# A change to a kernel

A Trainium2 kernel in raw Bass. Each change is traced through the code before it is run; then its result is given, and at the end why.

## The inputs

From the reference program:

~~~python
D_MODEL = 1024
BATCH = 1
SEQ = 512
DEPTH = 1
CHUNK = 64
EPS = 1e-6
N_BRANCH = 2
CONV_DIM = D_MODEL
CONV_WIDTH = 3
SSM_EXPAND = 2
D_SSM = SSM_EXPAND * D_MODEL
SSM_HEAD_DIM = 64
SSM_HEADS = D_SSM // SSM_HEAD_DIM
SSM_GROUPS = 8
SSM_STATE = 128
SSM_CONV_WIDTH = 4
SSM_CONV_DIM = D_SSM + 2 * SSM_GROUPS * SSM_STATE
DT_MIN = 1e-3
DT_MAX = 1e-1
D_FF = 4 * D_MODEL
N_MOD = 6
N_HEADS_A = 8
HEAD_DIM_A = 64
N_IDX_HEADS = 16
IDX_DIM = 64
TOPK_MAX = 256
N_HEADS_B = 8
QK_NOPE_DIM = 64
QK_ROPE_DIM = 32
V_DIM_B = 64
Q_LORA = 384
KV_LORA = 256
D_MIX = N_HEADS_A * HEAD_DIM_A + N_HEADS_B * V_DIM_B
D_FF_2 = 2816
ROPE_THETA = 10000.0
Q_BLOCK = 128
PROJ_SIZES = (
    N_HEADS_A * HEAD_DIM_A,
    HEAD_DIM_A,
    HEAD_DIM_A,
    N_IDX_HEADS * IDX_DIM,
    IDX_DIM,
    N_IDX_HEADS,
    Q_LORA,
    KV_LORA,
    QK_ROPE_DIM,
)
D_PROJ = sum(PROJ_SIZES)
_drawn_inputs = setup_inputs
def setup_inputs(seed=0):
    out = dict(first_inputs(seed))
    for name, value in second_inputs(seed + 1).items():
        if name != "x":
            out[name + "_2"] = value
    return out
def setup_inputs(seed=0):
    import zlib
    import numpy as np
    out = dict(_drawn_inputs(seed))
    spreads = {}
    factors = {'ssm_conv_b': 8.0,
     'd_skip': 4.972,
     'g_q_lat_2': 5.78,
     'g_kv_lat_2': 3.131,
     'g_ffn2_2': 3.033}
    for name, (base, spread) in spreads.items():
        noise = np.random.default_rng([zlib.crc32(name.encode()), seed]).standard_normal(out[name].shape)
        drawn = base * np.exp(spread * noise) if base else spread * noise
        out[name] = __import__('jax').numpy.asarray(drawn.astype(out[name].dtype))
    for name, factor in factors.items():
        out[name] = (out[name] * factor).astype(out[name].dtype)
    return out
~~~

## The kernel

This version passes the check below. Parts that the changes do not touch are left out, as marked.

~~~python
from contextlib import ExitStack
import numpy as np
import concourse.bass as bass
from concourse import mybir
T = 512
KT = 8
HEADS_A = 8
HEADS_B = 8
IDX_HEADS = 16
TOPK = 128
GROUPS = 8
HID1 = 32
HID2 = 22
PAR = [("b_ada", 48), ("ln1", 8), ("ln2", 8), ("conv_w", 24), ("ssm_w", 128), ("ssm_b", 32),
       ("ssm_norm", 16), ("fnorm", 8), ("gf1", 8), ("gmix", 8), ("gq", 3), ("gkv", 2), ("gf2", 8),
       ("gfin", 8), ("dskip", 16), ("dt_bias", 1), ("a_log", 1)]
PAR_AT = {}
PAR_N = 0
for _name, _n in PAR:
    PAR_AT[_name] = PAR_N
    PAR_N += _n
def cols(start, n=128):
    return list(range(start, start + n))
def units():
    out = []
    def k8(name, cs, k0=0, n=KT):
        out.append([(name, 128 * (k0 + k), cs) for k in range(n)])
    def group(g):
        for i in range(2):
            k8("w_in", cols(7168 + 128 * (2 * g + i)))
        k8("w_in", cols(9216 + 128 * g))
        k8("w_in", cols(10240 + 128 * g))
        for i in range(2):
            k8("w_in", cols(5120 + 128 * (2 * g + i)))
# ... lines 35 to 60 left out
    def ffn(gate, up, down):
        for i in range(HID2):
            k8(gate, cols(128 * i))
            k8(up, cols(128 * i))
        for j in range(8):
            for k0, n in ((0, 8), (8, 8), (16, 6)):
                k8(down, cols(128 * j), k0, n)
# ... lines 68 to 71 left out
    def halves(base, heads, start, dim, step):
        return [sum((cols(base + step * h + start + dim // 2 * n, dim // 2) for h in heads), []) for n in range(2)]
# ... lines 74 to 95 left out
class Lane:
    def __init__(self, sem):
        self.sem, self.n, self.todo = sem, 0, []
    def put(self, what, after=(), mark=True):
        waits = [a for a in after if a is not None]
        if mark:
            self.n += 1
        self.todo.append((what, waits, (self.sem, 1) if mark else None))
        return (self.sem, self.n)
    def dma(self, out, in_, slot, after=()):
        waits = [a for a in after if a is not None]
        slot.n += 16
        self.todo.append((lambda e: e.dma_start(out, in_), waits, (slot.sem, 16)))
        return (slot.sem, slot.n)
    def wait(self, *after):
        self.todo.append((None, [a for a in after if a is not None], None))
    def play(self, eng):
        had = {}
        for what, waits, signal in self.todo:
            for sem, count in waits:
                if had.get(sem, 0) < count:
                    eng.wait_ge(sem, count)
                    had[sem] = count
            if what is not None:
                i = what(eng)
                if signal is not None:
                    i.then_inc(signal[0], signal[1])
class Slot:
    def __init__(self, sem):
        self.sem, self.n = sem, 0
class Split:
    def __init__(self, hi, lo):
        self.hi, self.lo, self.ready = hi, lo, []
def program(nc, d, probe=None, upto=99):
    F, R, I32 = mybir.dt.float32, mybir.dt.float32r, mybir.dt.int32
    ALU, ACT, AX = mybir.AluOpType, mybir.ActivationFunctionType, mybir.AxisListType
    N_UNITS = d["w"].shape[0]
    WIDTH = [len(u[0][2]) for u in units()]
    SIZE = [len(u) * w for u, w in zip(units(), WIDTH)]
    ctx = ExitStack()
    with ctx:
        def sb(name, shape, dt=F):
            return ctx.enter_context(nc.sbuf_tensor(name, shape, dt))
        def sem(name):
            return ctx.enter_context(nc.semaphore(name))
        pe, act, dve, pool, sp = (Lane(sem(n)) for n in ("pe", "act", "dve", "pool", "sp"))
# ... lines 142 to 145 left out
        WORDS = 52304
        RING = 5
        UAT = WORDS - 8192
        RAT = UAT - 2048 * RING
        BASE = nc.sbuf_base
        placed = []
        UAT = WORDS - 8192
        def area(at, n, dt=F):
            assert at + n <= (WORDS if at >= RAT else RAT), (at, n)
            placed.append(nc.alloc_sbuf_tensor_at(f"a{len(placed)}", [128, n], dt, offset=BASE + 4 * at))
            return placed[-1][:, :]
        PS = ctx.enter_context(nc.psum_tensor("PS", [128, 8, 512], F))
        bank = [PS[:, b, :] for b in range(8)]
        def P(name, i, n=1):
            return par[:, PAR_AT[name] + i:PAR_AT[name] + i + n]
        def split_at(at):
            return Split(area(at, 512, R), area(at + 512, 512, R))
        U = [split_at(UAT + 1024 * k) for k in range(KT)]
        def mm(out, lhsT, rhs, start, stop, after=(), mark=False):
            return pe.put(lambda e: e.matmul(out, lhsT, rhs, start=start, stop=stop), after, mark)
        def tr(out, in_, after=(), mark=False, k=128):
            return pe.put(lambda e: e.transpose(out, in_, ident[0:k, 0:k]), after, mark)
        def acti(out, in_, func, after=(), scale=None, bias=None, accum=None):
            kw = {}
            if scale is not None:
                kw["scale"] = scale
            if bias is not None:
                kw["bias"] = bias
            if accum is not None:
                kw["accum_out"] = accum
            return act.put(lambda e: e.activation(out, in_, func, **kw), after)
        def tt(lane, out, a, b, op, after=()):
            return lane.put(lambda e: e.tensor_tensor(out, a, b, op), after)
        def ts(lane, out, a, s1, op0, after=(), s2=None, op1=None):
            if op1 is None:
                return lane.put(lambda e: e.tensor_scalar(out, a, s1, None, op0), after)
            return lane.put(lambda e: e.tensor_scalar(out, a, s1, s2, op0, op1), after)
        def stt(lane, out, a, s, b, op0, op1, after=(), accum=None):
            if accum is None:
                return lane.put(lambda e: e.scalar_tensor_tensor(out, a, s, b, op0, op1), after)
            return lane.put(lambda e: e.scalar_tensor_tensor(out, a, s, b, op0, op1, accum_out=accum),
                            after)
        def memset(lane, out, v, after=()):
            return lane.put(lambda e: e.memset(out, v), after)
        def to_split(s, src, after, free=(), lane=None):
            h = acti(s.hi, src, ACT.Copy, list(after) + list(free))
            lo = tt(lane or dve, s.lo, src, s.hi.bitcast(F), ALU.subtract, [h] + list(after) + list(free))
            s.ready = [h, lo]
            return lo
        W_RAW = [area(RAT + 2048 * i, 1024) for i in range(RING)]
        W_LO = [area(RAT + 2048 * i, 1024, R) for i in range(RING)]
        W_HI = [area(RAT + 2048 * i + 1024, 1024, R) for i in range(RING)]
# ... lines 198 to 201 left out
        def load(u):
            while len(loaded) < min(u + 1, N_UNITS):
                v = len(loaded)
                i, n = v % RING, SIZE[v]
                gone = [used[v - RING]] if v >= RING else []
                loaded.append(sp.dma(W_RAW[i][:, 0:n], d["w"][v, :, 0:n], w_slot[i], gone))
        def need(u):
            while len(split) < min(u + 1, N_UNITS):
                v = len(split)
                i, n = v % RING, SIZE[v]
                h = acti(W_HI[i][:, 0:n], W_RAW[i][:, 0:n], ACT.Copy, [loaded[v]])
                lane = pool if v in to_pool else dve
                lo = tt(lane, W_LO[i][:, 0:n], W_RAW[i][:, 0:n], W_HI[i][:, 0:n].bitcast(F), ALU.subtract, [h])
                split.append([h, lo])
        def ahead():
            u = len(used)
            load(u + RING - 1)
            need({4: 6}.get(u, u + 3))
            return u
# ... lines 221 to 224 left out
        def next_bank():
            b = Gemm.banks[Gemm.turn % len(Gemm.banks)]
            Gemm.turn += 1
            return b
        def cell(u, blk, x, out, first, last, after, mark):
            n = WIDTH[u]
            wh, wl = (w[u % RING][:, n * blk:n * blk + n] for w in (W_HI, W_LO))
            out = out[0:n]
            mm(out, wh, x.hi, first, False, split[u][0:1] + x.ready + list(after))
            mm(out, wh, x.lo, False, False)
            return mm(out, wl, x.hi, False, last, split[u][1:], mark)
        def product(xs, b=None, first=True, last=True):
            u = ahead()
            b = next_bank() if b is None else b
            for k, x in enumerate(xs):
                start, end = first and k == 0, k == len(xs) - 1
                done = cell(u, k, x, bank[b], start, last and end, Gemm.free[b] if start else (), end)
            used.append(done)
            return b, done
        def side(n, xs, bs=None):
            u = ahead() if used else 0
            bs = bs or [next_bank() for _ in range(n)]
            got = [None] * n
            for k, x in enumerate(xs):
                for i in range(n):
                    end = k == KT - 1
                    got[i] = cell(u + i, k, x, bank[bs[i]], k == 0, end,
                                  Gemm.free[bs[i]] if k == 0 else (), end)
            used.extend(got)
            return list(zip(bs, got))
        def rsqrt(x, at, after):
            n = x.shape[-1]
            y, a, b = (small[:, at + i * n:at + (i + 1) * n] for i in range(3))
            t = ts(dve, y.bitcast(I32), x.bitcast(I32), -0.5, ALU.mult, after, 1597463007.0, ALU.add)
            for _ in range(3):
                t = tt(dve, a, y, y, ALU.mult, [t])
                t = stt(dve, b, a, -0.5, x, ALU.mult, ALU.mult, [t])
                t = stt(dve, y, b, 1.5, y, ALU.add, ALU.mult, [t])
            return y, t
        def column_sums(sq, b, after, out, free=()):
            for c in range(4):
                t = tr(bank[b][:, 128 * c:128 * c + 128], sq[:, 128 * c:128 * c + 128],
                       list(after) + list(free), mark=c == 3)
            return dve.put(lambda e: e.tensor_reduce(
                out, bank[b].rearrange("p (a n) -> p a n", a=4), AX.X, ALU.add), [t])
        def broadcast(r, b, after, free=()):
            for c in range(4):
                t = mm(bank[b][:, 128 * c:128 * c + 128], r[:, c:c + 1].broadcast_to([128, 128]), ident[:, :],
                       True, True, list(after) + list(free) + [t_ident], c == 3)
            return t
        one_off = [0]
        def once(lane, out, in_, after=()):
            one_off[0] += 1
            return lane.dma(out, in_, Slot(sem(f"in{one_off[0]}")), after)
        MOD, MODB, G1, G2, DSK, GATE1, TINY, FNG = 0, 48, 96, 104, 112, 128, 136, 200
        X = [area(19456 + 1024 * c, 1024) for c in range(4)]
        TH = [area(24592, 512), area(25104, 512)]
        SILU = area(24592, 1024)
        cB = area(29456, 1024)
        Y2 = [area(30992, 512), area(31504, 512)]
        SQ = [area(32016, 512), area(32528, 512)]
        SQ2 = area(32016, 1024)
        STAGE = [area(1024 * i, 1024) for i in range(16)]
# ... lines 288 to 300 left out
        def mod(m, j, w, t_w, on=None):
            acc = small[:, MOD + 8 * m + j:MOD + 8 * m + j + 1]
            if on is None:
                return stt(dve, w, w, 0.5, cB, ALU.mult, ALU.mult, [t_w, t_c2], accum=acc)
            t = tt(on, w, w, cB, ALU.mult, [t_w, t_c2])
            return acti(w, w, ACT.Copy, [t], scale=0.5, accum=acc)
# ... lines 307 to 309 left out
        t, t1 = None, t_c2
# ... lines 311 to 356 left out
        Y = [split_at(1024 * k) for k in range(KT)]
        PC = [area(8192 + 512 * j, 512) for j in range(8)]
        PSB = [area(12288 + 512 * j, 512) for j in range(8)]
        XS = [[area(16384 + 1024 * i + 512 * n, 512) for n in range(2)] for i in range(2)]
        BT, CT = area(18432, 512), area(18944, 512)
        ABC = [area(19456 + 2048 * i, 2048).rearrange("p (h n) -> p h n", h=4) for i in range(2)]
        XP = [area(23552 + 520 * i, 520) for i in range(2)]
        Z = [area(25616 + 512 * i, 512) for i in range(2)]
        FB = area(26640, 1024).rearrange("p (i n) -> p i n", i=2)
        SO = area(27664, 768)
        XDT = [area(28432 + 512 * i, 512) for i in range(2)]
        XE = [area(29456 + 768 * i, 768) for i in range(2)]
        TMP = area(33040, 384)
        TOK = area(33424, 448).rearrange("p (a h) -> p a h", a=14)
        PAIRS = [(0, 1), (0, 2), (0, 3), (1, 2), (1, 3), (2, 3)]
        t_zero = [memset(pool, XP[i][:, 0:3], 0.0) for i in range(2)]
        t_dsk = ts(dve, small[:, DSK:DSK + 16], P("dskip", 0, 16), 0.5, ALU.mult, [t_par])
        ADA = [area(17408, 1024), area(27664, 1024)]
# ... lines 375 to 377 left out
        def more_ada():
            if len(ada_in) < len(ada_left):
                i = len(ada_in)
                m, j = ada_left[i]
                ada_in.append(sp.dma(ADA[i % 2], d["ada"][8 * m + j], ada_slot[i % 2], ada_sum[i - 2:i - 1] if i > 1 else ()))
                if i == 0:
                    return
            if len(ada_sum) < len(ada_left):
                i = len(ada_sum)
                ada_sum.append(mod(*ada_left[i], ADA[i % 2], ada_in[i], pool if i % 2 and i < 24 else None))
        steps = {}
        def step_sizes(b, t):
            H = 32
            tmp = [area(8192 + 512 * i, 512)[0:H, :] for i in range(16)]
            x, a, u, z, z2, q, p, DT, DA, A, FX = tmp[:11]
            E = area(8192 + 512 * 11, 768)[0:H, :]
# ... lines 394 to 442 left out
            slot = Slot(sem("scr"))
# ... lines 444 to 495 left out
        before = None
# ... lines 497 to 520 left out
        D, O, TT, YD, YO = 3, 4, 5, 6, 7
# ... lines 522 to 531 left out
        def load_abc(g):
            abc_ready[g] = sp.dma(ABC[g % 2].rearrange("p h n -> p (h n)"),
                                  d["scr"][4 * g:4 * g + 4].rearrange("h n -> (h n)").partition_broadcast(128),
                                  abc_slot[g % 2], [steps["scr"]] + free["abc"][g % 2])
        def load_fb(g):
            for r in range(2):
                src = d["scr"][32 + 4 * g + r:32 + 4 * g + 4:2].partition_broadcast(64)
                fb_ready[g] = sp.dma(FB[64 * r:64 * r + 64], src, fb_slot, [steps["scr"]] + free["fb"])
        def decay(g, r):
            e = ABC[g % 2][:, r, :].rearrange("p (a n) -> p a n", a=4)
            neg = TOK[:, 4:8, 4 * g + r].unsqueeze(2).broadcast_to([128, 4, 128])
            t1 = tt(pool, e, e, neg, ALU.subtract, [abc_ready[g], steps["tok"]])
            t2 = pool.put(lambda p: p.affine_select(e, e, [[0, 4], [1, 128]], ALU.is_ge, -1e30, base=0,
                                                    channel_multiplier=-1), [t1])
            yield
            m_ready[g, r] = acti(ABC[g % 2][:, r, :], ABC[g % 2][:, r, :], ACT.Exp, [t2])
        def scan(g):
            B, C, X = BT, CT, XS[g % 2]
# ... lines 550 to 648 left out
            def before():
                next(Late.older, None)
                next(Late.newer, None)
            def after(work=iter(())):
                next(Late.newer, None)
                next(Late.decay, None)
                Late.older, Late.newer = Late.newer, work
# ... lines 656 to 683 left out
        def z_tile(k, i, b, t):
            th = TH[i]
            t1 = acti(th, bank[b], ACT.Tanh, [t] + th_free[i], scale=0.5)
            yield
            z_ready[k] = stt(dve, Z[k], th, 1.0, bank[b], ALU.add, ALU.mult, [t1] + z_free[k])
            Gemm.free[b], th_free[i] = [z_ready[k]], [z_ready[k]]
            yield
# ... lines 691 to 731 left out
        GS = [area(20480 + 512 * j, 512) for j in range(8)]
# ... lines 733 to 738 left out
        for j in range(16):
# ... lines 740 to 757 left out
            if j == 6:
                abc_gone = free["abc"][0] + free["abc"][1]
        u_gone = [t]
        RES = [area(16384 + 512 * j, 512) for j in range(8)]
        gone = xs_free[0] + xs_free[1] + bc_free + abc_gone
        t_r = [once(sp, RES[j], d["x"][j], gone) for j in range(8)]
        MT = [TH[0], TH[1]]
        MX = U
        mt_free = [th_free[0], th_free[1]]
        for j in range(8):
# ... lines 768 to 772 left out
            t3 = tt(dve, m, m, PC[j], ALU.add, [t2, pc_ready[j]])
            mt_free[j % 2] = [to_split(MX[j], m, [t3], u_gone)]
        SQA = [area(26624 + 512 * i, 512) for i in range(2)]
        SQT = [area(27648 + 512 * i, 512) for i in range(2)]
        RB, RB1 = area(28672, 512), area(29184, 512)
        TM = [area(30208 + 512 * i, 512) for i in range(7)]
        HID = [split_at(1024 * i) for i in range(16)] + [split_at(20480 + 1024 * i) for i in range(6)]
# ... lines 780 to 784 left out
        def squares(j, scales):
            out = []
            for n, s in enumerate(scales):
                if j == 0:
                    t = acti(SQA[n], RES[j], ACT.Square, [r_ready[j], t_fng] + sqa_free[n], scale=s)
                else:
                    i = (len(scales) * j + n) % 2
                    t = acti(SQT[i], RES[j], ACT.Square, [r_ready[j], t_fng] + sqt_free[i], scale=s)
                    t = tt(dve, SQA[n], SQA[n], SQT[i], ALU.add, [t, sq_ready[n]])
                    sqt_free[i] = [t]
                out.append(t)
            sq_ready[:] = out
        def feed(j, scale, gone):
            h = acti(U[j].hi, RES[j], ACT.Copy, [r_ready[j], t_fng, t_par] + gone, scale=scale)
            lo = stt(dve, U[j].lo, RES[j], scale, U[j].hi.bitcast(F), ALU.mult, ALU.subtract, [h] + gone)
            U[j].ready = [h, lo]
        sq_ready = [None, None]
        t_fng = tt(dve, small[:, FNG:FNG + 8], P("fnorm", 0, 8), P("gf1", 0, 8), ALU.mult, [t_par])
        def root_mean(out):
            m = small[:, TINY:TINY + 4]
            t = column_sums(SQA[0], 6, [sq_ready[0]], m, Gemm.free[6])
            sqa_free[0] = [t]
            t = ts(dve, m, m, 1 / 1024, ALU.mult, [t], 1e-6, ALU.add)
            r, t = rsqrt(m, TINY + 4, [t])
            yield
            t = broadcast(r, 7, [t], Gemm.free[7])
            t = acti(RB, bank[7], ACT.Copy, [t] + rb_free)
            Gemm.free[6], Gemm.free[7] = [t], [t]
            out.append(t)
# ... lines 814 to 824 left out
        for k in range(KT):
# ... lines 826 to 829 left out
            t4 = ts(dve, un, xn, g, ALU.mult, [t3, t_g2] + tm_free[2 + k % 2], sh, ALU.add)
            tl = tt(pool if k % 2 else dve, U[k].lo, un, U[k].hi.bitcast(F), ALU.subtract, [t4, t_h, t_wo])
            tm_free[k % 2], tm_free[2 + k % 2] = [t_h, t4], [tl]
            U[k].ready = [t_h, tl]
# ... lines 834 to 837 left out
        for half in range(2):
            first = side(2, U) if half == 0 else []
            for i in range(16):
# ... lines 841 to 844 left out
                t2 = tt(dve, TM[k], TM[k], TM[k], ALU.mult, [t1])
                tm_free[k] = [to_split(HID[i], TM[k], [t2], [t_down])]
            t_up = t
            for j in range(8):
# ... lines 849 to 857 left out
        def ffn(chain, got, aside, down_gone, then):
# ... lines 859 to 862 left out
            for i in range(HID2):
# ... lines 864 to 871 left out
                tm_free[th], tm_free[c] = [t4], [t5]
                tm_free[a] = [to_split(HID[i], TM[a], [t5], down_gone)]
                next(aside, None)
            rb_free[:] = [t3]
# ... lines 876 to 903 left out
        def normed_residual():
            for j in range(8):
                r_ready[j] = stt(dve, RES[j], RES[j], P("fnorm", j), RB1, ALU.mult, ALU.mult,
                                 [out1[0], r_ready[j]] + U[j].ready)
                yield
        def then_mix(j, gone):
            feed(j, P("gmix", j), [gone])
            squares(j, [1.0])
        got, out1 = [], []
        t_down = ffn(two_root_means(got), got, normed_residual(), [t_down], then_mix)
        QI = [area(512 * i, 512) for i in range(8)]
        QA = [area(4096 + 512 * i, 512) for i in range(4)]
        KA = [area(6144 + 512 * i, 512) for i in range(2)]
        KI = [area(7168 + 512 * i, 512) for i in range(2)]
        B_AT, B_N = [0, 128, 384, 768], [128, 256, 384, 512]
        ACC = [area(8192 + B_AT[q], B_N[q]) for q in range(4)]
        VA = area(9472, 256).rearrange("p (a n) -> p a n", a=4)
        WI = area(9728, 64).rearrange("p (a n) -> p a n", a=4)
        COS_A, SIN_A, COS_B, SIN_B = (area(9792 + 512 * i, 512) for i in range(4))
        COS_K, SIN_K = area(31232, 512), area(31744, 512)
        CQ = [split_at(11840 + 1024 * i) for i in range(3)]
        KX = [area(14912, 512), area(15424, 512)]
        TRI = area(31744, 512)
        MX8 = area(16064, 24)
        STAT = area(16088, 64)
        CKV = [split_at(20480 + 1024 * i) for i in range(2)]
        V = [area(22528 + 512 * i, 512) for i in range(4)]
        LAT = [area(24576 + 512 * i, 512) for i in range(4)] + [area(32256, 512)]
        PB = [[area(24576 + 1024 * i + 512 * r, 512) for r in range(2)] for i in range(4)]
        TURN = [[area(at + 512 * i, 512) for i in range(4)] for at in (29184, 22528)]
        PT = [[area(29696 + 1024 * i + 512 * r, 512) for r in range(2)] for i in range(2)]
        QH = [area(UAT + 512 * i, 512) for i in range(8)]
        KH = [area(UAT + 4096 + 512 * i, 512) for i in range(8)]
        ATT = [split_at(11840 + 1024 * i) for i in range(4)] + [split_at(1024 * i) for i in range(4)]
        tm_all = sum(tm_free, [])
        hid_gone = [t_down] + tm_all
        t_tab = [once(sp, x, d["tab"][i], hid_gone)
                 for i, x in enumerate((COS_K, SIN_K, COS_A, SIN_A, COS_B, SIN_B))]
        t_pad = [memset(dve, x, 0.0, hid_gone) for x in KA + KI][-1]
        turn_free = [list(tm_all), list(tm_all)]
        turns[0] = 0
        class Rope:
            def __init__(self, cos, sin, ready):
                self.cos, self.sin, self.ready = cos, sin, ready
                self.i = turns[0] % 2
                turns[0] += 1
                self.m = TURN[self.i]
            def x(self, src, after, lane=None):
                f = turn_free[self.i]
                self.a = [tt(lane or dve, self.m[n], src, c, ALU.mult, after + self.ready + f)
                          for n, c in ((0, self.cos), (2, self.sin))]
                return self.a
            def y(self, src, after, lane=None):
                f = turn_free[self.i]
                self.b = [tt(lane or dve, self.m[n], src, c, ALU.mult, after + self.ready + f)
                          for n, c in ((1, self.sin), (3, self.cos))]
                return self.b
            def sums(self, rows, outs, after=(), lane=None):
                m = self.m
                t = [tt(lane or dve, outs[n], m[2 * n][rows], m[2 * n + 1][rows], (ALU.subtract, ALU.add)[n],
                        self.a + self.b + list(after)) for n in range(2)]
                turn_free[self.i] = t
                return t
        got = []
# ... lines 968 to 971 left out
        next(chain, None)
        t_turn = [tt(pool, x, x, RB, ALU.mult, [got[0], t_tab[2 + i]]) for i, x in enumerate((COS_A, SIN_A))]
        t_kx = []
        for i, (b, t) in enumerate(first):
            t_kx.append(tt(dve, KX[i], bank[b], RB, ALU.mult, [t, got[0]] + hid_gone))
            Gemm.free[b] = [t_kx[i]]
        for i in range(2):
            for c in range(4):
                t_m = tr(bank[6 + i][:, 128 * c:128 * c + 128], KX[i][:, 128 * c:128 * c + 128],
                         [t_kx[i]] + Gemm.free[6 + i], c == 3)
            mt = bank[6 + i].rearrange("p (a n) -> p a n", a=4)
            t_va = acti(VA[:, :, 32 * i:32 * i + 32], mt[:, :, 64:96], ACT.Copy, [t_m] + hid_gone)
            if i == 0:
                t_wi = acti(WI, mt[:, :, 112:128], ACT.Copy, [t_m] + hid_gone, scale=2.0 ** -5)
            Gemm.free[6 + i] = [(act.sem, act.n)]
        k_turn = Rope(COS_K, SIN_K, t_tab[0:2])
        k_turn.x(KX[0], [t_kx[0]])
        k_turn.y(KX[1], [t_kx[1]], pool)
        t_kr = k_turn.sums(slice(0, 128), KX, [t_m])
        t_k = []
        for n in range(2):
            for x, at in ((KI, 32), (KA, 0)):
                for r in range(2):
                    t_k.append(acti(x[r][64 * n + 32 * r:64 * n + 32 * r + 32], KX[n][at:at + 32], ACT.Copy,
                                    [t_kr[n], t_pad]))
        def index_scores(i, t_q):
            where = {}
# ... lines 999 to 1007 left out
            for q in (3, 2, 1):
                for r in range(2):
                    w = WI[:, q, 2 * i + r:2 * i + r + 1]
                    if i == 0 and r == 0:
                        t = ts(dve, ACC[q], PSR[q][:, r, :], w, ALU.mult, [where[q], t_wi] + hid_gone)
                    else:
                        t = stt(dve, ACC[q], PSR[q][:, r, :], w, ACC[q], ALU.mult, ALU.add,
                                [where[q], acc_ready[q]])
                    acc_ready[q] = t
                relu_free[q] = [t]
        PSR = {3: area(31232, 1024).rearrange("p (r n) -> p r n", r=2),
               2: area(32256, 768).rearrange("p (r n) -> p r n", r=2),
               1: area(33024, 512).rearrange("p (r n) -> p r n", r=2)}
        relu_free = {q: t_kr for q in (1, 2, 3)}
        idx_free = {3: [], 2: [], 1: []}
        Gemm.banks = [0, 1, 2]
        acc_ready = {}
        waiting = []
        for i in range(8):
            b, t = more.pop(0) if more else product(U)
            if i % 2 == 0:
                turn = Rope(COS_A, SIN_A, t_turn)
                Gemm.free[b] = turn.x(bank[b], [t])
            else:
                Gemm.free[b] = turn.y(bank[b], [t])
                for n in range(2):
                    x = QI[i - 1 + n]
                    waiting.append((i - 1 + n, turn.sums(slice(64 * n, 64 * n + 64), (x[0:64], x[64:128]), hid_gone)))
            if len(waiting) > 2:
                index_scores(*waiting.pop(0))
        def top_keys():
            for q in (1, 2, 3):
                acc_ready[q] = pool.put(lambda e, q=q: e.affine_select(
                    ACC[q], ACC[q], [[-1, B_N[q]]], ALU.is_ge, -1e38, base=128 * q, channel_multiplier=1),
                    [acc_ready[q]])
            t = memset(pool, ACC[0], 0.0, hid_gone)
            acc_ready[0] = pool.put(lambda e: e.affine_select(
                ACC[0], ACC[0], [[-1, 128]], ALU.is_ge, -1e30, base=0, channel_multiplier=1), [t])
            yield
            for n in range(TOPK // 8):
                for q in (1, 2, 3):
                    m = MX8[:, 8 * q - 8:8 * q]
                    t = dve.put(lambda e, m=m, q=q: e.max(m, ACC[q]), [acc_ready[q]])
                    acc_ready[q] = dve.put(lambda e, m=m, q=q: e.match_replace(ACC[q], m, ACC[q], -2e38), [t])
                    yield
            for q in (1, 2, 3):
                acc_ready[q] = ts(dve, ACC[q], ACC[q], -1.5e38, ALU.is_gt, [acc_ready[q]], -1e30, ALU.mult)
            yield
        selecting = top_keys()
        def select(n):
            for _ in range(n):
                next(selecting, None)
        lat_ready = []
        for i in range(5):
            b, t = product(U)
            lat_ready.append(tt(dve, LAT[i], bank[b], RB, ALU.mult, [t] + hid_gone))
            Gemm.free[b] = [lat_ready[i]]
            if waiting:
                index_scores(*waiting.pop(0))
            else:
                select(2)
        def latent_norm(rows, g, n, sq, tiny, b, outs):
            t_s = None
            for x, i in rows:
                dst = SQA[sq] if t_s is None else SQT[sq]
                t = acti(dst, LAT[i], ACT.Square, [lat_ready[i], t_s] + sqa_free[sq] + sqt_free[sq])
                if t_s is not None:
                    t = tt(dve, SQA[sq], SQA[sq], SQT[sq], ALU.add, [t, t_s])
                t_s = t
            m = STAT[:, tiny:tiny + 4]
            yield
            t = column_sums(SQA[sq], b, [t_s], m, Gemm.free[b] + idx_free[2] + idx_free[1])
            sqa_free[sq] = [t]
            t = ts(dve, m, m, 1 / n, ALU.mult, [t], 1e-6, ALU.add)
            r, t = rsqrt(m, TINY + 4 + 16 * sq, [t])
            yield
            t = broadcast(r, b, [t])
            yield
            for x, i in rows:
                t1 = stt(dve, LAT[i], LAT[i], P(g, x), bank[b], ALU.mult, ALU.mult, [t])
                to_split(outs[x], LAT[i], [t1], hid_gone)
            Gemm.free[b] = [t1]
        norms = [latent_norm([(0, 0), (1, 1), (2, 2)], "gq", 384, 0, 0, 6, CQ),
                 latent_norm([(0, 3), (1, 4)], "gkv", 256, 1, 4, 7, CKV)]
        t_qa = []
        for i in range(4):
            b, t = product(U)
            for x in norms:
                next(x, None)
            if i % 2 == 0:
                turn = Rope(COS_A, SIN_A, t_turn)
                Gemm.free[b] = turn.x(bank[b], [t])
            else:
                Gemm.free[b] = turn.y(bank[b], [t])
                for n in range(2):
                    x = QA[i - 1 + n]
                    t_qa.append(turn.sums(slice(64 * n, 64 * n + 64), (x[0:64], x[64:128]), hid_gone))
            select(2)
        u_gone = [(t_in := used[-1])]
        def several(outs):
            u = ahead()
            got = []
            for b, parts in outs:
                for n, (blk, x) in enumerate(parts):
                    t = cell(u, blk, x, bank[b], n == 0, n == len(parts) - 1, Gemm.free[b] if n == 0 else (),
                             n == len(parts) - 1)
                got.append((b, t))
            used.append(t)
            return got
        def half_copy(i, out, src, after):
            if i % 2:
                return dve.put(lambda e: e.tensor_copy(out, src), after)
            return acti(out, src, ACT.Copy, after)
        slot_h = Slot(sem("heads"))
        q_ready, k_ready, v_ready = [[] for _ in range(8)], [[] for _ in range(8)], []
        for h in range(8):
            for n in range(2):
                k_ready[h].append(sp.dma(KH[h][64 + 16 * n:80 + 16 * n], KX[n][96:112], slot_h, t_kr + u_gone))
        for n in range(3):
            outs = [(next_bank(), [(3 * i + k, CQ[k]) for k in range(3)]) for i in range(2)]
            made = several(outs)
            if n == 0:
                turn = Rope(COS_B, SIN_B, t_tab[4:6])
                (b0, t0), (b1, t1) = made
                Gemm.free[b0], Gemm.free[b1] = turn.x(bank[b0], [t0]), turn.y(bank[b1], [t1])
                outs = [turn.m[0], turn.m[2]]
                t = turn.sums(slice(0, 128), outs)
                for h in range(8):
                    for i in range(2):
                        q_ready[h].append(sp.dma(QH[h][64 + 16 * i:80 + 16 * i], outs[i][16 * h:16 * h + 16], slot_h,
                                                 t + u_gone))
            else:
                for i, (b, t) in enumerate(made):
                    for r in range(2):
                        h = 2 * (2 * n - 2 + i) + r
                        t1 = half_copy(i, QH[h][0:64], bank[b][64 * r:64 * r + 64], [t] + u_gone)
                        q_ready[h].append(t1)
                    Gemm.free[b] = [t1]
            select(2)
        outs = [((0, 1, 2, 3)[i], [(2 * i + k, CKV[k]) for k in range(2)]) for i in range(4)]
        Gemm.free[3] = Gemm.free[3] + idx_free[3]
        for i, (b, t) in enumerate(several(outs)):
            for r in range(2):
                t1 = half_copy(i, KH[2 * i + r][0:64], bank[b][64 * r:64 * r + 64], [t] + u_gone)
                k_ready[2 * i + r].append(t1)
            Gemm.free[b] = [t1]
        select(2)
        u = ahead()
        for c in range(4):
            b = 4 + c
            cs = slice(128 * c, 128 * c + 128)
            n = 0
            for k in range(2):
                ws = [w[u % RING][:, 512 * k:512 * k + 512] for w in (W_HI, W_LO)]
                for x, w in ((CKV[k].hi, ws[0]), (CKV[k].lo, ws[0]), (CKV[k].hi, ws[1])):
                    t = mm(bank[b], x[:, cs], w, n == 0, n == 5,
                           split[u] + CKV[k].ready + Gemm.free[b] + idx_free[3] + idx_free[2] + idx_free[1], n == 5)
                    n += 1
            v_ready.append(half_copy(c, V[c], bank[b], [t] + turn_free[0] + turn_free[1]))
            Gemm.free[b] = [v_ready[c]]
        used.append(t)
        select(2)
        heads_in = [(slot_h.sem, slot_h.n)]
        t_tri = memset(pool, TRI, 0.0, relu_free[1] + relu_free[2] + relu_free[3] + heads_in)
        t_tri = pool.put(lambda e: e.affine_select(TRI[:, 384:512], TRI[:, 384:512], [[-1, 128]], ALU.is_ge, -1e30,
                                                   base=0, channel_multiplier=1), [t_tri])
        steps_of = [(t, qs) for t in range(8) for qs in ((3,), (2,), (1, 0))]
        s_free = [list(Gemm.free[b]) for b in range(4)]
        t_free = [list(Gemm.free[b]) for b in (4, 5)]
        out_free = [list(Gemm.free[b]) for b in (6, 7)]
        p_free = [list(heads_in) for _ in range(4)]
        pt_free = [heads_in + relu_free[1] + relu_free[2] + relu_free[3] for _ in range(2)]
        FIG = [[STAT[:, 8 + 12 * i + 4 * n:12 + 12 * i + 4 * n] for n in range(3)] for i in range(4)]
        att_gone = [t_in] + heads_in
        state = {}
        def spans(qs):
            at, out = 0, []
            for q in qs:
                out.append((q, at, at + B_N[q]))
                at += B_N[q]
            return out
        def scores(i):
            t, qs = steps_of[i]
            for r in range(2):
                h, b = (2 * t + r) % 8, 2 * (i % 2) + r
                for q, a, z in spans(qs):
                    rows = slice(128 * q, 128 * q + 128)
                    if t < 4:
                        done = mm(bank[b][:, a:z], QH[h][0:96, rows], KH[h][0:96, 0:B_N[q]], True, True,
                                  heads_in + q_ready[h] + k_ready[h] + s_free[b], q == qs[-1])
                    else:
                        done = mm(bank[b][:, a:z], QA[h // 2][:, rows], KA[r][:, 0:B_N[q]], True, True,
                                  t_qa[h // 2] + t_k + s_free[b], q == qs[-1])
                state["s", i, r] = done
        def masked(i):
# ... lines 1203 to 1205 left out
            for r in range(2):
                b = 2 * (i % 2) + r
                for n, (q, a, z) in enumerate(spans(qs)):
                    m = top[:, 2 * r + n:2 * r + n + 1]
                    mask = TRI[:, 384 - 128 * q:512] if t < 4 else ACC[q]
                    tm = dve.put(lambda e, a=a, z=z, b=b, r=r, m=m, mask=mask: e.tensor_tensor_reduce(
                        PB[i % 4][r][:, a:z], bank[b][:, a:z], mask, 1.0, -3e38, ALU.add, ALU.max, m),
                        [state["s", i, r], t_tri if t < 4 else acc_ready[q]] + p_free[i % 4])
                s_free[b] = [tm]
            n = len(qs)
# ... lines 1216 to 1223 left out
        def normed(i):
# ... lines 1225 to 1227 left out
            x = total[:, 0:4].rearrange("p (r n) -> p r n", r=2)[:, :, 0:n]
            tr_ = dve.put(lambda e: e.reciprocal(x, x), [state["e", i]])
            out = []
            for r in range(2):
                for n, (q, a, z) in enumerate(spans(qs)):
                    p = PB[i % 4][r][:, a:z]
                    w = total[:, 2 * r + n:2 * r + n + 1]
                    if r == 0:
                        out.append(ts(pool, p, p, w, ALU.mult, [tr_]))
                    elif i < 12:
                        out.append(acti(p, p, ACT.Copy, [tr_], scale=w))
                    else:
                        out.append(ts(dve, p, p, w, ALU.mult, [tr_]))
            state["p", i] = out
        def turned(i):
            t, qs = steps_of[i]
            for r in range(2):
                for q, a, z in spans(qs):
                    for c in range(a, z, 128):
                        last = q == qs[-1] and c + 128 == z
                        done = tr(bank[4 + r][:, c:c + 128], PB[i % 4][r][:, c:c + 128],
                                  state["p", i] + t_free[r], last)
                n = z
                if r == 0:
                    te = acti(PT[i % 2][r][:, 0:n], bank[4 + r][:, 0:n], ACT.Copy, [done] + pt_free[i % 2])
                else:
                    te = dve.put(lambda e: e.tensor_copy(PT[i % 2][1][:, 0:n], bank[5][:, 0:n]),
                                 [done] + pt_free[i % 2])
                t_free[r] = [te]
                state["t", i, r] = te
            p_free[i % 4] = [done]
        def values(i):
            t, qs = steps_of[i]
            b = 6 + t % 2
            for q, a, z in spans(qs):
                for s in range(q + 1):
                    for r in range(2):
                        h = 2 * t + r
                        v = V[s][:, 64 * h:64 * h + 64] if t < 4 else VA[:, s, :]
                        done = mm(bank[b][64 * r:64 * r + 64, 128 * q:128 * q + 128], v,
                                  PT[i % 2][r][:, a + 128 * s:a + 128 * s + 128], s == 0, s == q,
                                  [state["t", i, r], t_va] + v_ready + out_free[t % 2],
                                  s == q and r == 1 and q == qs[-1])
            pt_free[i % 2] = [done]
            if qs[-1] == 0:
                out_free[t % 2] = [to_split(ATT[(t + 4) % 8], bank[b], [done], att_gone)]
        N_STEPS = len(steps_of)
        for i in range(-2, N_STEPS + 1):
# ... lines 1276 to 1282 left out
            if 0 <= i < N_STEPS:
                turned(i)
            if 0 <= i - 1:
                values(i - 1)
# ... lines 1287 to 1304 left out
        def then_end(j, gone):
            squares(j, [1.0])
# ... lines 1307 to 1311 left out
        for _ in root_mean(got):
            pass
        out_slot = Slot(sem("out"))
        for j in range(8):
            o = (TM + [RB1])[j]
            t = stt(dve, o, RES[j], P("gfin", j), RB, ALU.mult, ALU.mult, [got[0], r_ready[j]] + sum(tm_free, []))
            t_out = (sp, act)[j % 2].dma(d["out"][j], o, out_slot, [t])
        sp.wait(t_out)
        assert len(used) == N_UNITS
        block = ctx.enter_context(nc.Block())
        @block.tensor
        def _(e):
            pe.play(e)
        @block.scalar
        def _(e):
            act.play(e)
        @block.vector
        def _(e):
            dve.play(e)
        @block.gpsimd
        def _(e):
            pool.play(e)
        @block.sync
        def _(e):
            sp.play(e)
def rope_tables():
    pos = np.arange(T, dtype=np.float32)
    out = []
    freq = [np.float32(10000.0) ** (-np.arange(0, dim, 2, dtype=np.float32) / np.float32(dim)) for dim in (64, 32)]
    for rows in ([freq[0]] * 3 + [freq[1]] * 2, [freq[0]] * 4, [freq[1]] * 8):
        ang = (np.concatenate(rows)[:, None] * pos[None, :]).astype(np.float32)
        out += [np.cos(ang).astype(np.float32), np.sin(ang).astype(np.float32)]
    return np.stack(out)
def layout(inputs):
# ... lines 1346 to 1348 left out
    for u, blocks in enumerate(plan):
        for i, (name, row, cs) in enumerate(blocks):
            m = a[name][0]
            n, full = len([c for c in cs if c >= 0]), len(cs)
            w[u, :, full * i:full * i + n] = m[row:row + 128, cs[:n]]
    def by_tile(v):
        return v.reshape(-1, 128).T
    par = {
# ... lines 1357 to 1363 left out
        "dt_bias": np.tile(a["dt_bias"][0], 4)[:, None], "a_log": np.tile(a["a_log"][0], 4)[:, None],
# ... lines 1365 to 1370 left out
        "ada": a["w_ada"][0].T.reshape(48, 128, 1024),
        "par": np.concatenate([par[name] for name, _ in PAR], axis=1),
        "ident": np.eye(128, dtype=np.float32),
        "tab": rope_tables(),
    }
def kernel(**inputs):
    import concourse.bacc as bacc
    from concourse.bass_utils import run_bass_kernel_spmd
    arrays = {k: np.ascontiguousarray(v) for k, v in layout(inputs).items()}
    nc = bacc.Bacc("TRN2", target_bir_lowering=False, num_devices=1)
    f32 = mybir.dt.float32
    d = {k: nc.dram_tensor("in_" + k, v.shape, f32, kind="ExternalInput").ap() for k, v in arrays.items()}
    d["scr"] = nc.dram_tensor("scr", (64, T), f32, kind="Internal").ap()
    d["out"] = nc.dram_tensor("out", (KT, 128, T), f32, kind="ExternalOutput").ap()
    program(nc, d)
    r = run_bass_kernel_spmd(nc, [{"in_" + k: v for k, v in arrays.items()}], core_ids=[0])
    y = np.asarray(r.results[0]["out"])
    return np.ascontiguousarray(y.reshape(1024, T).T)[None]
~~~

## The check

Each version is built for the chip and then run in the instruction-level simulator with its race detector on. The run must end, and the outputs must be finite and agree with the reference within bounds. A version can fail by a data race, a semaphore race, a deadlock, NaN or inf, wrong values, a read of memory that it has not written, or a refusal by the build. The simulator fills memory that was never written with NaN and refuses most reads of bytes that still belong to an earlier tile.

## Change 1, to the kernel above

~~~diff
--- before.py
+++ after.py
@@ -932,8 +932,8 @@
         PB = [[area(24576 + 1024 * i + 512 * r, 512) for r in range(2)] for i in range(4)]
         TURN = [[area(at + 512 * i, 512) for i in range(4)] for at in (29184, 22528)]
         PT = [[area(29696 + 1024 * i + 512 * r, 512) for r in range(2)] for i in range(2)]
-        QH = [area(UAT + 512 * i, 512) for i in range(8)]
-        KH = [area(UAT + 4096 + 512 * i, 512) for i in range(8)]
+        QH_ALL, KH_ALL = (area(UAT + 4096 * i, 4096).rearrange("p (h n) -> p h n", h=8) for i in range(2))
+        QH, KH = ([x[:, h, :] for h in range(8)] for x in (QH_ALL, KH_ALL))
         ATT = [split_at(11840 + 1024 * i) for i in range(4)] + [split_at(1024 * i) for i in range(4)]
         tm_all = sum(tm_free, [])
         hid_gone = [t_down] + tm_all
@@ -1044,12 +1044,16 @@
             acc_ready[0] = pool.put(lambda e: e.affine_select(
                 ACC[0], ACC[0], [[-1, 128]], ALU.is_ge, -1e30, base=0, channel_multiplier=1), [t])
             yield
-            for n in range(TOPK // 8):
-                for q in (1, 2, 3):
+            found = []
+            for n in range(TOPK // 8 * 3 + 1):
+                if n < TOPK // 8 * 3:
+                    q = 1 + n % 3
                     m = MX8[:, 8 * q - 8:8 * q]
-                    t = dve.put(lambda e, m=m, q=q: e.max(m, ACC[q]), [acc_ready[q]])
+                    found.append((q, m, dve.put(lambda e, m=m, q=q: e.max(m, ACC[q]), [acc_ready[q]])))
+                if n > 0:
+                    q, m, t = found.pop(0)
                     acc_ready[q] = dve.put(lambda e, m=m, q=q: e.match_replace(ACC[q], m, ACC[q], -2e38), [t])
-                    yield
+                yield
             for q in (1, 2, 3):
                 acc_ready[q] = ts(dve, ACC[q], ACC[q], -1.5e38, ALU.is_gt, [acc_ready[q]], -1e30, ALU.mult)
             yield
@@ -1085,7 +1089,7 @@
             yield
             for x, i in rows:
                 t1 = stt(dve, LAT[i], LAT[i], P(g, x), bank[b], ALU.mult, ALU.mult, [t])
-                to_split(outs[x], LAT[i], [t1], hid_gone)
+                to_split(outs[x], LAT[i], [t1], hid_gone, pool)
             Gemm.free[b] = [t1]
         norms = [latent_norm([(0, 0), (1, 1), (2, 2)], "gq", 384, 0, 0, 6, CQ),
                  latent_norm([(0, 3), (1, 4)], "gkv", 256, 1, 4, 7, CKV)]
@@ -1120,9 +1124,9 @@
             return acti(out, src, ACT.Copy, after)
         slot_h = Slot(sem("heads"))
         q_ready, k_ready, v_ready = [[] for _ in range(8)], [[] for _ in range(8)], []
-        for h in range(8):
-            for n in range(2):
-                k_ready[h].append(sp.dma(KH[h][64 + 16 * n:80 + 16 * n], KX[n][96:112], slot_h, t_kr + u_gone))
+        for n in range(2):
+            sp.dma(KH_ALL[64 + 16 * n:80 + 16 * n], KX[n][96:112].unsqueeze(1).broadcast_to([16, 8, 512]), slot_h,
+                   t_kr + u_gone)
         for n in range(3):
             outs = [(next_bank(), [(3 * i + k, CQ[k]) for k in range(3)]) for i in range(2)]
             made = several(outs)
@@ -1132,15 +1136,19 @@
                 Gemm.free[b0], Gemm.free[b1] = turn.x(bank[b0], [t0]), turn.y(bank[b1], [t1])
                 outs = [turn.m[0], turn.m[2]]
                 t = turn.sums(slice(0, 128), outs)
-                for h in range(8):
-                    for i in range(2):
-                        q_ready[h].append(sp.dma(QH[h][64 + 16 * i:80 + 16 * i], outs[i][16 * h:16 * h + 16], slot_h,
-                                                 t + u_gone))
+                slot_t, t_out = Slot(sem("turned")), []
+                for i in range(2):
+                    row = 64 + 128 * i
+                    t_out.append(sp.dma(d["scr"][row:row + 128], outs[i], slot_t, t))
+                for i in range(2):
+                    row = 64 + 128 * i
+                    sp.dma(QH_ALL[64 + 16 * i:80 + 16 * i], d["scr"][row:row + 128].rearrange("(h f) n -> f h n", h=8),
+                           slot_h, t_out[-1:] + u_gone)
             else:
                 for i, (b, t) in enumerate(made):
                     for r in range(2):
                         h = 2 * (2 * n - 2 + i) + r
-                        t1 = half_copy(i, QH[h][0:64], bank[b][64 * r:64 * r + 64], [t] + u_gone)
+                        t1 = half_copy(0, QH[h][0:64], bank[b][64 * r:64 * r + 64], [t] + u_gone)
                         q_ready[h].append(t1)
                     Gemm.free[b] = [t1]
             select(2)
@@ -1148,7 +1156,7 @@
         Gemm.free[3] = Gemm.free[3] + idx_free[3]
         for i, (b, t) in enumerate(several(outs)):
             for r in range(2):
-                t1 = half_copy(i, KH[2 * i + r][0:64], bank[b][64 * r:64 * r + 64], [t] + u_gone)
+                t1 = half_copy(0, KH[2 * i + r][0:64], bank[b][64 * r:64 * r + 64], [t] + u_gone)
                 k_ready[2 * i + r].append(t1)
             Gemm.free[b] = [t1]
         select(2)
@@ -1163,7 +1171,7 @@
                     t = mm(bank[b], x[:, cs], w, n == 0, n == 5,
                            split[u] + CKV[k].ready + Gemm.free[b] + idx_free[3] + idx_free[2] + idx_free[1], n == 5)
                     n += 1
-            v_ready.append(half_copy(c, V[c], bank[b], [t] + turn_free[0] + turn_free[1]))
+            v_ready.append(half_copy(0, V[c], bank[b], [t] + turn_free[0] + turn_free[1]))
             Gemm.free[b] = [v_ready[c]]
         used.append(t)
         select(2)
@@ -1248,7 +1256,7 @@
                         done = tr(bank[4 + r][:, c:c + 128], PB[i % 4][r][:, c:c + 128],
                                   state["p", i] + t_free[r], last)
                 n = z
-                if r == 0:
+                if r == 0 or i < 12:
                     te = acti(PT[i % 2][r][:, 0:n], bank[4 + r][:, 0:n], ACT.Copy, [done] + pt_free[i % 2])
                 else:
                     te = dve.put(lambda e: e.tensor_copy(PT[i % 2][1][:, 0:n], bank[5][:, 0:n]),
@@ -1380,7 +1388,7 @@
     nc = bacc.Bacc("TRN2", target_bir_lowering=False, num_devices=1)
     f32 = mybir.dt.float32
     d = {k: nc.dram_tensor("in_" + k, v.shape, f32, kind="ExternalInput").ap() for k, v in arrays.items()}
-    d["scr"] = nc.dram_tensor("scr", (64, T), f32, kind="Internal").ap()
+    d["scr"] = nc.dram_tensor("scr", (320, T), f32, kind="Internal").ap()
     d["out"] = nc.dram_tensor("out", (KT, 128, T), f32, kind="ExternalOutput").ap()
     program(nc, d)
     r = run_bass_kernel_spmd(nc, [{"in_" + k: v for k, v in arrays.items()}], core_ids=[0])
~~~

### Trace

1. The hunks, in order.
 - QH and KH become views of two [128, 8, 512] tensors at `UAT` and `UAT + 4096`.
 - `top_keys` is skewed: one `max`, then the previous `match_replace`, over 49 trips. It touches MX8 and ACC.
 - `latent_norm` puts the low half of CQ and CKV on the pool lane.
 - The 16 KX copies become two broadcast DMAs on `slot_h`.
 - The 16 rope copies become two stores to `scr` rows 64 to 319 on a new semaphore "turned", then two gathers into QH_ALL.
 - The QH, KH and V copies all go to the scalar engine through `half_copy(0, ...)`.
 - `turned` puts the r = 1 copy on the scalar engine for i < 12.
 - `scr` grows from 64 to 320 rows.

2. QH_ALL and KH_ALL. `UAT = WORDS - 8192`, so the two areas end at `UAT + 8192 = WORDS`, which meets the assertion in `area`. Head h of the rearranged view starts at 512·h, the old address. No byte moves.

3. `top_keys`, by hand.
 - n = 0: `max` for q = 1; `found` holds one entry.
 - n = 1: `max` for q = 2, then `match_replace` for q = 1.
 - n = 2: `max` for q = 3, then the replace for q = 2.
 - n = 3: `max` for q = 1 waits on `acc_ready[1]`, set at n = 1, so ACC[1] is updated and its eight MX8 words are already consumed.
 - n = 47: `max` for q = 3 and the replace for q = 2. n = 48: only the replace for q = 3.
 Each q gets 16 of each. The lambdas bind `m=m, q=q`, so the later reassignment by `found.pop(0)` is harmless. Each replace waits on its own `t`.

4. Does the threshold still get emitted before `masked` uses ACC at t >= 4? The `is_gt` instructions came at the 50th `next` and now come at the 51st. Printed calls before the step loop: `waiting` has 3 entries after the QI loop, so the five-latent loop selects twice (4); QA adds 8; the three Q trips add 6; K adds 2; V adds 2. That is 22. The other 29 must come from lines that are left out. The passing kernel needed 28 from there; whether one more exists is not shown. This stays an open margin of one.

5. Pool split. `lo` waits on `[h] + list(after) + list(free)`: the scalar copy, the vector `t1` and `hid_gone`. Its operands are all in SBUF, so GpSimd's lack of PSUM access does not matter; W_LO is already written on the pool lane with the same dtype. The consumers wait through `x.ready` in `cell`, or `CKV[k].ready` in the V product.

6. LAT is now read by pool; can PB (24576 up, written by the vector engine) overwrite it early? The step-0 write waits on `state["s", i, r]`. Those scores wait on `k_ready`, whose copies follow matmuls that waited for both CKV splits, and on `q_ready`, whose matmuls waited for all CQ splits. The reads precede the write. LAT[4] at 32256 was shared with PSR[2], but the eight `index_scores` are emitted before `LAT[4]` is written, and between them the vector engine's first `max` waits on the pool's `affine_select`, which waited on their last `acc_ready[1]`.

7. KX broadcast. The source `KX[n][96:112].unsqueeze(1).broadcast_to([16, 8, 512])` repeats only a source; the destination names each element once. Partitions stay in dim 0 on both sides, as the Trainium skill's DMA page requires. The waits `t_kr + u_gone` are kept. The entries removed from `k_ready` and `q_ready` are covered: `scores` waits on `heads_in`, whose count is now 4 × 16 = 64, the full sum of every DMA on `slot_h`. No partial count is waited on.

8. The round trip through `scr`. The stores raise "turned" to 32; the gathers wait on `t_out[-1:]`, which is count 32, so both stores have landed. The DMA page says that only the full increment means the data has landed, and here the total is awaited. The gather `"(h f) n -> f h n"` with h = 8 reads row `64 + 128i + 16h + f` into `QH_ALL[64 + 16i + f, h]`, exactly the old mapping from `outs[i][16h + f]`. The last row is 319, inside 320. The earlier store into `scr` is in left-out `step_sizes` lines; the printed reads use only rows below 64.

9. Do V's copies overwrite the store source? `turns` starts at 0; `k_turn`, four QI ropes and two QA ropes make seven, so the COS_B rope has `i = 1` and TURN[1] at 22528, which is V's space. V[0] and V[2] lie on `m[0]` and `m[2]`, and the V copy names only `turn_free`, not the stores. The order must come from elsewhere. Call the first Q unit a. The SP lane waits for "turned" at 32 before it issues the gathers. `load(a + 5)`, called by the next `ahead`, is issued later on SP. At unit a + 2, `need(a + 5)` puts a scalar `Copy` waiting on `loaded[a + 5]`. The V copies are at a + 4 on the same scalar queue, which is strict FIFO and had to pass that wait. The chain orders the stores' reads before the V writes. V[1] and V[3], now also scalar, overwrite `m[1]` and `m[3]`, read by the sums in `turn_free`.

10. Can SP block for ever on "turned"? The stores depend on unit a, whose weights were issued earlier (`load(u + RING - 1)`), and on rope sums emitted earlier. Every wait names an already emitted signal, so no cycle forms.

11. Scalar copies of QH, KH and V. `Gemm.free[b]` and `v_ready` hold the scalar ticket, which `s_free`, `t_free`, `out_free` and `cell` wait on. PSUM reads are legal for ScalarE.

12. `turned` with r = 1 on scalar: `acti(PT[i % 2][r]..., bank[4 + r]...)` takes its operands eagerly and waits on `done` and `pt_free`. `values` waits on `state["t", i, r]`, and `t_free[r]` guards bank 5. PT[0][1] at 30208 lies on TURN[0][2]; its vector readers precede the step's vector `masked` instruction, on which `done` depends through `normed`.

13. Weighing. The riskiest new access is the DMA read of `m[0]` and `m[2]` before V reuses them; SP's wait on `t_out[-1:]` followed by the scalar wait on `loaded[a + 5]` closes it. The one unresolved item is the extra `yield` against unseen `select` calls, which would give wrong values if the margin were zero. No printed line shows a failure, so a pass is forecast.

Verdict before the run: it passes the check (chance of passing: 83 in 100).

### Result

The version passed the check.

## Why change 1 passed

A near version read memory that it had not written, or went out of bounds:

~~~text
RuntimeError: Attempt to read data for sbuf tensor a276_325 (id: 286) accessed memory that's potentially conflicting with
  - a292_341 (line 155, 
~~~

From that version to this one:

~~~diff
--- before.py
+++ after.py
@@ -933,7 +933,6 @@
         TURN = [[area(at + 512 * i, 512) for i in range(4)] for at in (29184, 22528)]
         PT = [[area(29696 + 1024 * i + 512 * r, 512) for r in range(2)] for i in range(2)]
-        QH = [area(UAT + 512 * i, 512) for i in range(8)]
-        KH = [area(UAT + 4096 + 512 * i, 512) for i in range(8)]
         QH_ALL, KH_ALL = (area(UAT + 4096 * i, 4096).rearrange("p (h n) -> p h n", h=8) for i in range(2))
+        QH, KH = ([x[:, h, :] for h in range(8)] for x in (QH_ALL, KH_ALL))
         ATT = [split_at(11840 + 1024 * i) for i in range(4)] + [split_at(1024 * i) for i in range(4)]
         tm_all = sum(tm_free, [])
~~~

The easiest place to break was ownership of the head bytes. Rows 64 to 95 are now written through the whole-tensor views, by the DMAs into `KH_ALL[64 + 16 * n:80 + 16 * n]` and `QH_ALL[64 + 16 * i:80 + 16 * i]`. Rows 0 to 63 are written, and `QH[h][0:96, rows]` and `KH[h][0:96, ...]` read, through the per-head names.

`QH, KH = ([x[:, h, :] for h in range(8)] for x in (QH_ALL, KH_ALL))` makes those names views of the same two tensors, so writer and reader agree.

The near version kept sixteen separate `area(UAT + ...)` tensors and allocated QH_ALL and KH_ALL over the same addresses. Its run refused a read of `a276_325` as conflicting with `a292_341`. The numbers differ by sixteen, which fits QH[0] followed by the rest of QH, all of KH, then QH_ALL; the reader is likely the first QH score matmul, though the message names no instruction.

The rule comes from the check and this message: most reads, under one tensor, of bytes last written under another that overlaps it are refused. The addresses are equal in both versions.

The other new risk, V overwriting `turn.m[0]` and `turn.m[2]` while they are stored, is ordered by SP's wait on `t_out[-1:]` before later weight loads.

On a chip. No chip run of this version is shown, and a pass in the simulator leaves that open.

The trace in hindsight. The forecast was right. The decisive order is in step 9, and its numbers recount: seven earlier ropes, so TURN[1] at 22528; "turned" at 32; weight load a + 5 split at a + 2; V at a + 4. Step 7's 64 is four DMAs of 16. Step 2 checked only addresses and not under which tensor the bytes are written and read, which is the risk the near version hit. Step 4 rested on left-out `select` calls: 22 printed, 29 more needed against 28 before; the pass settles that the values agree, without showing those lines. Step 8's earlier `scr` store and step 12's `masked` and `normed` order also rested partly on left-out lines.

To carry over. When per-head buffers become slices of one whole buffer so that a single DMA can fill them, check that the per-head names are views of that same allocation, since at equal addresses most reads through one allocation of bytes last written through another are refused by this simulator.
